# A change to a kernel

A Trainium2 kernel in raw Bass. Each change is traced through the code before it is run; then its result is given, and at the end why.

## The inputs

From the reference program:

~~~python
D_MODEL = 1024
BATCH = 1
SEQ = 512
DEPTH = 1
DN_HEADS = 4
DN_HEAD_DIM = 128
DN_WIDTH = DN_HEADS * DN_HEAD_DIM
DN_CONV = 5
DN_CHUNK = 64
N_DIR = 2
SWA_Q_HEADS = 8
SWA_KV_HEADS = 2
SWA_HEAD_DIM = 64
SWA_WIDTH = SWA_Q_HEADS * SWA_HEAD_DIM
SWA_KV_WIDTH = SWA_KV_HEADS * SWA_HEAD_DIM
WINDOW = 128
BLOCK = 128
ROPE_THETA = 10000.0
EPS = 1e-6
MIX_WIDTH = DN_WIDTH + SWA_WIDTH
SPLITS = (DN_WIDTH, DN_WIDTH, DN_WIDTH, DN_WIDTH, N_DIR * DN_HEADS, N_DIR * DN_HEADS,
          SWA_WIDTH, SWA_KV_WIDTH, SWA_KV_WIDTH, SWA_WIDTH)
IN_WIDTH = 4 * DN_WIDTH + 2 * N_DIR * DN_HEADS + 2 * SWA_WIDTH + 2 * SWA_KV_WIDTH
MIX_WIDTH_2 = D_MODEL
ATT_WIDTH = MIX_WIDTH_2 // 2
GMLP_WIDTH = MIX_WIDTH_2 - ATT_WIDTH
ATT_HEAD_DIM = 64
N_ATT_HEADS = ATT_WIDTH // ATT_HEAD_DIM
N_GMLP_GROUPS = 8
GMLP_GROUP_DIM = GMLP_WIDTH // N_GMLP_GROUPS
CHUNK = 128
Q_BLOCK = 128
D_FF = 2816
CONV_WIDTH = 3
Q_END = ATT_WIDTH
K_END = 2 * ATT_WIDTH
V_END = 3 * ATT_WIDTH
def setup_inputs(seed=0):
    out = dict(first_inputs(seed))
    for name, value in second_inputs(seed + 1).items():
        if name != "x":
            out[name + "_2"] = value
    return out
def setup_inputs(seed=0):
    import zlib
    import numpy as np
    out = dict(_drawn_inputs(seed))
    spreads = {}
    factors = {'norm_w': 3.627,
     'dn_out_norm_w': 5.81,
     'swa_q_norm_w': 8.0,
     'swa_k_norm_w': 8.0,
     'swa_sinks': 8.0,
     'norm_mix_g_2': 3.922,
     'gmlp_norm_g_2': 31.745,
     'norm_ffn_g_2': 13.064,
     'conv_b_2': 27.709,
     'norm_final_g_2': 21.596,
     'b_spatial_2': 4.2,
     'b_forget_2': 3.957}
    for name, (base, spread) in spreads.items():
        noise = np.random.default_rng([zlib.crc32(name.encode()), seed]).standard_normal(out[name].shape)
        drawn = base * np.exp(spread * noise) if base else spread * noise
        out[name] = __import__('jax').numpy.asarray(drawn.astype(out[name].dtype))
    for name, factor in factors.items():
        out[name] = (out[name] * factor).astype(out[name].dtype)
    return out
~~~

## The kernel

This version passes the check below. Parts that the changes do not touch are left out, as marked.

~~~python
import math
import numpy as np
import concourse.bass as bass
from concourse import mybir
F32 = mybir.dt.float32
F32R = mybir.dt.float32r
BF16 = mybir.dt.bfloat16
ALU = mybir.AluOpType
ACT = mybir.ActivationFunctionType
AX = mybir.AxisListType
KB = 1024
BASE = 16512
# ... lines 13 to 65 left out
def const_tile():
# ... lines 67 to 75 left out
    put("ones", 1.0)
# ... lines 77 to 106 left out
    def then_inc(self, sem, n):
        return self
# ... lines 109 to 112 left out
class Mark:
# ... lines 114 to 116 left out
    def up(self, key):
        self.n += 1
        assert self.value.setdefault(key, self.n) == self.n, (self.sem.name, key)
        return self.sem
    def at(self, key):
        return self.sem, self.value.get(key, 1)
# ... lines 123 to 125 left out
    def wait_ge(self, sem, value):
        if self.seen.get(sem.name, 0) < value:
            self.seen[sem.name] = value
            self.e.wait_ge(sem, value)
class Ring:
    def __init__(self, emptied, held, at):
        self.emptied, self.held, self.at = emptied, held, at
    def over(self, ids):
        self.ids, self.i = list(ids), 0
    def take(self, key, by, hold=False):
# ... lines 136 to 139 left out
        assert key not in self.at, key
        self.at[key] = (b, self.emptied[b])
# ... lines 142 to 146 left out
def program(nc, x, xt, wflat, cfd, ppd, prd, wsd, tbd, seld, out):
    psum = [nc.alloc_psum_tensor(f"bank{i}", [128, 512], F32) for i in range(8)]
    def sb(name, shape, dt, kb):
        return nc.alloc_sbuf_tensor_at(name, shape, dt, offset=BASE + int(round(kb * KB)))
    NS = 4
    RAW = [sb(f"raw{i}", [128, 1024], F32, 4 * i) for i in range(NS)]
    WH = [sb(f"wh{i}", [128, 1024], F32R, 16 + 4 * i) for i in range(NS)]
    WL = [sb(f"wl{i}", [128, 1024], F32R, 32 + 4 * i) for i in range(NS)]
    C0 = 48
    CT = sb("consts", [128, NCF], F32, C0)
    PT_ = sb("pparams", [128, NPP], F32, C0 + 12)
    RT = sb("rparams", [128, NPR], F32, C0 + 13.125)
    GAIN = sb("gain", [128, 1024], F32, C0 + 16.25)
    NUb = sb("nub", [128, 128], BF16, C0 + 20.25)
    IDb = sb("idb", [128, 128], BF16, C0 + 20.75)
    M3 = sb("m3", [128, 384], F32, C0 + 21)
    CE = sb("ceps", [128, 2], F32, C0 + 22.5)
    small_at = [C0 + 22.625]
    def small(name, cols, shape=None):
        t = sb(name, shape or [128, cols], F32, small_at[0])
        small_at[0] += ((cols * 4 + 31) // 32 * 32) / KB
        assert small_at[0] <= C0 + 28
        return t
    Z0 = C0 + 28
    def zb(name, shape, dt, kb):
        n = 1
        for s in shape[1:]:
            n *= s
        assert kb + n * (2 if dt == BF16 else 4) / KB <= 131.8, name
        return sb(name, shape, dt, Z0 + kb)
    def cf(name, i=0):
        a, w = CF[name]
        return CT[:, a + 128 * i:a + 128 * (i + 1)] if name == "LM" else CT[:, a:a + w]
# ... lines 180 to 189 left out
    XT = zb("xt", [128, 8, 512], F32, 48)
    RB = zb("rb", [128, 512], F32, 116)
    XS1 = zb("xs1", [128, 4, 1024], F32, 88)
    QK = zb("qk", [128, 8, 512], F32, 48)
    VC = zb("vc", [128, 4, 512], F32, 64)
# ... lines 195 to 200 stand in the diff
    R1 = zb("r1", [128, 512], F32, 122)
    R2 = zb("r2", [128, 512], F32, 124)
    SQQ = zb("sqq", [128, 4, 512], F32, 72)
    SQK = zb("sqk", [128, 4, 128], F32, 80)
    TURN = {what: zb("turn" + what, [128, 2, 4, 64], F32, at) for what, at in (("q", 118), ("k", 120))}
    QHL = [sb(f"qhl{h}", [128, 512], F32R, 2 * h) for h in range(8)]
# ... lines 207 to 209 left out
    SS = [small(f"ss{i}", 4) for i in range(3)]
# ... lines 211 to 214 left out
    BETA, NBETA, NGC, GG, SPA, SPB, GC, GL, EG, EGL, EL, NBEG = (g4(n) for n in (
# ... lines 216 to 219 left out
    SSK = small("ssk", 8, [128, 4, 2])
# ... lines 221 to 231 left out
    def work(i, *at):
        at = dict(zip(("XZ", "DD", "MR", "DT"), at))
# ... lines 234 to 250 left out
    WORK = [work(0, *four_at(zb, 32)), work(1, *four_at(sb, 16)), work(2, *four_at(sb, 32)),
            work(3, (zb, (112, 124)), two_at(zb, 108), two_at(sb, C0 + 16.25), two_at(zb, 104))]
# ... lines 253 to 257 left out
    SCAN = [dict(VB=zb("vb0", [128, 512], F32, 68), KD=zb("kd0", [128, 512], F32, 36),
                 VN=zb("vn0", [128, 512], F32, 40), S=zb("s0", [128, 512], F32, 112)),
            dict(VB=zb("vb1", [128, 512], F32, 70), KD=zb("kd1", [128, 512], F32, 46),
                 VN=zb("vn1", [128, 512], F32, 66), S=zb("s1", [128, 512], F32, 124))]
    WS = sb("ws", [128, 8, 128], F32, C0 + 3)
    TB = sb("tb", [128, 896], F32, C0 + 7)
    SEL = sb("sel", [96, 8, 128], BF16, C0 + 7)
    C3 = sb("c3", [96, 512], BF16, C0 + 10.5)
# ... lines 266 to 302 left out
    def mark(name):
        marks.append(Mark(nc, name))
        return marks[-1]
    const_set = mark("const_set")
    w_hi, w_lo, dense = mark("w_hi"), mark("w_lo"), mark("dense")
# ... lines 308 to 314 stand in the diff
    proj = mark("proj")
    inv_p, inv_a, inv_v, inv_g = mark("inv_p"), mark("inv_a"), mark("inv_v"), mark("inv_g")
    scan_p, scan_a, scan_v, scan_g = mark("scan_p"), mark("scan_a"), mark("scan_v"), mark("scan_g")
    swa_p, swa_a, swa_v, swa_g = mark("swa_p"), mark("swa_a"), mark("swa_v"), mark("swa_g")
    dn_a, dn_v, dn_g = mark("dn_a"), mark("dn_v"), mark("dn_g")
    resid = mark("resid")
    fg_p, fg_a, fg_v = mark("fg_p"), mark("fg_a"), mark("fg_v")
    fa_p, fa_a, fa_v, fa_g, fa_l = mark("fa_p"), mark("fa_a"), mark("fa_v"), mark("fa_g"), mark("fa_l")
    qk_hi, qk_lo, v_lo = mark("qk_hi"), mark("qk_lo"), mark("v_lo")
    gm_p, gm_a, gm_v, gm_g = mark("gm_p"), mark("gm_a"), mark("gm_v"), mark("gm_g")
    ffn_a, ffn_v, act_hi, act_lo = mark("ffn_a"), mark("ffn_v"), mark("act_hi"), mark("act_lo")
    fin_a, fin_v, fin_g = mark("fin_a"), mark("fin_v"), mark("fin_g")
# ... lines 327 to 350 left out
    G, BI = Ring(emptied, held, BANK), Ring(emptied, held, BANK)
    do = lambda *a: ORDER.append(a)
    issued = [NS, 0]
    last_split = [27]
    def w_ahead(u):
        u = min(u, last_split[0], NU - 1)
        while issued[1] <= u:
# ... lines 358 to 360 left out
            do("prep", issued[1])
# ... lines 362 to 365 left out
    def split(which, tb, half):
        G.take((which, tb, half), (x_lo, (which, tb, half)))
        do("split", which, tb, half)
# ... lines 369 to 384 left out
    G.over(range(8))
    do("begin")
    issued[1] = 1
    for k in range(8):
        if k < 2:
            do("prep_half", k)
        do("x_split", k)
        if k % 2:
            w_ahead(k // 2)
    for tb in range(4):
        do("stat", 0, tb)
        do("scale", 0, tb)
    do("masks")
    for u0, by in ((U_Q, lambda tb: (proj, ("q", tb))), (U_KV, lambda tb: (proj, ("v", tb)))):
        for tb in range(4):
            G.take(("tok", u0, tb), by(tb))
        for i in range(4):
# ... lines 402 to 406 left out
            if u0 == U_KV:
                do("rope_sq", i)
# ... lines 409 to 411 left out
        if u0 == U_Q:
            do("rope_tables")
            G.take("rb", (norm_a, "rb"))
            do("rms_row")
    def qk_norm():
        for j in range(8):
            G.take(("qsum", j), (qk_a, ("ln", j)))
            do("qsum", j)
            yield
        for j in range(8):
            do("qexp", j)
# ... lines 423 to 429 left out
    def gates():
# ... lines 431 to 433 left out
        do("gate2")
        yield
    def rope_turn(ids):
        for i in ids:
            G.take(("rope", i), (rope_v, ("lo", i, 1)))
            do("rope_t", i)
            yield
    def invert(cb):
# ... lines 442 to 449 left out
        do("inv_m", cb)
# ... lines 451 to 456 left out
        do("inv_mt", cb)
# ... lines 458 to 463 left out
        for lvl in range(1, 7):
            take(("x", lvl), (inv_v, ("x", cb, lvl)))
            do("inv_x", cb, lvl)
            if lvl == 2:
                do("inv_tri", cb)
            if lvl == 4:
                do("inv_causal", cb)
# ... lines 471 to 473 left out
            do("inv_d", cb, lvl)
# ... lines 475 to 477 left out
        do("inv_x7", cb)
# ... lines 479 to 483 left out
    def swa():
        pieces = 32
        for n in range(pieces + 2):
# ... lines 487 to 497 left out
            if 0 <= n - 2 < pieces:
                do("swa_o", n - 2)
# ... lines 500 to 503 left out
    for j in range(12):
# ... lines 505 to 509 left out
        if j < 9:
            do("conv_rms", j)
            do("conv_copy", j)
        if j:
            do("conv", j - 1)
            do("silu", j - 1)
        if j == 0:
            do("gate_dt")
        if j == 2:
            do("gate_beta")
        if j >= 9:
            do("conv_rms", j)
# ... lines 522 to 526 left out
        if 2 <= j <= 9:
            do("square", j - 2)
        if j in (1, 4):
            step(g2)
    do("conv", 11)
    do("silu", 11)
    G.over((0, 1, 2, 3))
    g1 = in_turn(qk_norm(), *(g for i in range(4) for g in (rope_turn((i,)), to_tokens("v", (i,)))), rope_turn((4,)), to_tokens("k"))
    PREP = {(0, 2): U_SZ + 2, (1, 1): U_SZ + 3, (1, 3): U_Z, (2, 2): U_Z + 1, (3, 0): U_Z + 2, (4, 0): U_Z + 3}
    def tok_pieces(u0, name):
        ids, i = G.ids, G.i
        G.over((0, 1, 2, 3))
        for tb in range(4):
            G.take(("tok", u0, tb), (proj, (name, tb)))
        G.ids, G.i = ids, i
        for n in range(16):
            k, tb = n // 4, n % 4
            do("tok_b", u0, k, "n0", SLOT0, 512, tb)
            if (u0 - U_SZ + k, tb) in PREP:
                w_ahead(PREP[u0 - U_SZ + k, tb])
            if k == 3 and u0 == U_SZ:
                do("tok_end", u0, tb)
# ... lines 549 to 556 stand in the diff
    BI.over((4,))
    gi = [invert(cb) for cb in range(4)]
    gs = swa()
    decays = [(cb, d) for cb in EARLY + LATE for d in range(2)]
    for n in tok_pieces(U_Z, "z"):
# ... lines 562 to 567 left out
        if 7 <= n < 15:
            do("inv_mb", *decays[n - 7])
        if n in (12, 14):
            step(gi[EARLY[n // 2 - 6]])
        if n == 13:
            BANK[("swa", 5)] = (5, emptied[5])
            G.over((6, 7))
            step(gs)
    assert not step(g1)
    for b in (4, 6, 7):
        BANK[("swa", b)] = (b, emptied[b])
    BI.over((0, 1, 2, 3))
# ... lines 580 to 593 left out
    for g in gi:
        assert not step(g)
# ... lines 596 to 600 left out
    BI.over(range(8))
    G = BI
    def take_at(b, key, by):
        BI.over((b,))
# ... lines 605 to 656 left out
    do("z_gain")
# ... lines 658 to 664 left out
    BI.over((2, 4))
    split("m1", 0, 1)
    split("m1", 1, 1)
    scan_qs(1, 3)
    scan_vn(1, 3)
    BI.over((0, 2))
    split("m1", 2, 1)
    split("m1", 3, 1)
# ... lines 673 to 679 left out
    BI.over((2, 4, 0, 1))
# ... lines 681 to 910 left out
    for tb in range(4):
        do("down_last", tb)
        do("finish", tb)
    do("end")
    def x_at(X, which, tb, half):
        slot = slot_of[which]
        a, d_ = slot[half * 4], slot[half * 4 + 2]
        ts = slice(tb * 128, (tb + 1) * 128)
        if slot[half * 4 + 3] == a + 3:
            return X[:, a:a + 4, ts]
        return X[:].rearrange("p (a b) n -> p a b n", b=2)[:, a // 2:d_ // 2 + 1:(d_ - a) // 2, :, ts]
# ... lines 922 to 934 left out
    def sync_engine(e):
        on = On(e)
# ... lines 937 to 949 left out
        def begin():
# ... lines 951 to 972 left out
        def b2_load():
# ... lines 974 to 977 left out
            on.wait_ge(*rope_v.at("ko"))
# ... lines 979 to 995 left out
        def finish(tb):
# ... lines 997 to 1001 left out
        return dict(begin=begin, load=load, x_again=x_again, b2_load=b2_load, twice=twice, gain=gain, finish=finish, end=end)
    def pool_engine(e):
        on = On(e)
        def prep(u):
            n = widths[u]
            on.wait_ge(*w_hi.at(u))
            if u == U_F:
                lo = slice(32, 40)
                wh, raw = (t_[:].rearrange("p (k c) -> p k c", c=128)[:, :, lo] for t_ in (WH[u % NS], RAW[u % NS]))
                e.tensor_tensor(wh, raw, wh.bitcast(F32), ALU.subtract).then_inc(w_lo.up(u), 1)
                return
            e.tensor_tensor(WL[u % NS][:, 0:n], RAW[u % NS][:, 0:n], WH[u % NS][:, 0:n].bitcast(F32), ALU.subtract).then_inc(w_lo.up(u), 1)
        def prep_half(k):
            on.wait_ge(*w_hi.at(0 if k else "first"))
# ... lines 1016 to 1021 stand in the diff
            on.wait_ge(*inv_v.at(("mb0", cb, d)))
            e.tensor_tensor(h3(mb), h3(mb), bc4((cf("SL"), cf("SU"))[d]), ALU.mult).then_inc(inv_g.up(("mb1", cb, d)), 1)
            if d:
                on.wait_ge(*inv_g.at(("mb1", cb, 1)))
                both = W["MB"][0][:]
                e.tensor_tensor(both, both, mb, ALU.add).then_inc(inv_g.up(("mb", cb)), 1)
        def inv_first(cb):
            W = WORK[cb]
            on.wait_ge(*inv_g.at(("m", cb)))
            for d in range(2):
                e.tensor_tensor(h3(W["DD"][:, lower(d)]), h3(raw(cb)), bc4(cf("LM", d)), ALU.mult).then_inc(
                    inv_g.up(("dd", cb, 0, d)), 1)
        def inv_d(cb, lvl):
# ... lines 1035 to 1040 left out
        def inv_tri(cb):
# ... lines 1042 to 1045 left out
            for d in (1, 0):
                e.tensor_tensor(h3(MP[cb][:, d, :]), h3(raw(cb)), bc4(cf(("triL", "triU")[d])), ALU.mult).then_inc(
                    inv_g.up(("mp", cb, d)), 1)
        def inv_x7(cb):
            W = WORK[cb]
            on.wait_ge(*const_set.at("half"))
            for d in range(2):
# ... lines 1053 to 1055 left out
                e.tensor_tensor(h3(W["NH"][d][:]), h3(W["DT"][:, upper(d)].bitcast(F32)), bc4(HALF[:]), ALU.subtract).then_inc(
                    inv_g.up(("nh", cb, d)), 1)
        def inv_causal(cb):
            for d in range(2):
                at = h3(AT[cb][:, d, :])
                on.wait_ge(*inv_v.at(("a0", cb, d)))
                e.tensor_tensor(at, at, bc4(cf(("triU", "triL")[d])), ALU.mult).then_inc(inv_g.up(("a", cb, d)), 1)
        def inv_m(cb):
            r = h3(raw(cb))
            on.wait_ge(*inv_v.at(("m0", cb)))
            e.tensor_tensor(r, r, bc4(cf("ident")), ALU.add).then_inc(inv_g.up(("m", cb)), 1)
        def z_gain():
# ... lines 1068 to 1072 left out
        def swa_o(n):
# ... lines 1074 to 1101 left out
        def fa_low(j):
            on.wait_ge(*x_hi.at(("m2", j)))
            e.tensor_tensor(XL[:, j, :], ATT[:, j, :], XH[:, j, :].bitcast(F32), ALU.subtract).then_inc(fa_l.up(j), 1)
        def gm_w():
            on.wait_ge(s_b2, 48)
            for half in range(2):
                w4 = WS[:, 4 * half:4 * half + 4, :]
                e.tensor_tensor(w4, w4, bc4(cf("triU")), ALU.mult).then_inc(gm_g.up(("w", half)), 1)
        def gm_sq(n):
            on.wait_ge(*proj.at(("vg", n)))
            on.wait_ge(*fg_v.at("lo"))
            if n > 1:
                on.wait_ge(*gm_v.at(("ss", n - 2)))
            e.tensor_tensor(VSQ[n % 2][:], VG[:, n, :], VG[:, n, :], ALU.mult).then_inc(gm_g.up(("sq", n)), 1)
        def gm_gain(tb):
            on.wait_ge(*gm_v.at(("ss", 3)))
            on.wait_ge(s_params, 32)
            e.tensor_tensor(VG[:, tb, :], VG[:, tb, :], pr("gmlp_norm_g_2"), ALU.mult).then_inc(gm_g.up(("gain", tb)), 1)
        def finish(tb):
            if tb == 3:
# ... lines 1122 to 1128 stand in the diff
        def act(out_, in_, f, up, **k):
            return e.activation(out_, in_, f, **k).then_inc(up, 1)
        def begin():
            e.dma_start(RAW[0][:, 0:512], unit0[:, 0:512]).then_inc(s_w_first, 16)
            e.dma_start(PT_[:, 0:8], ppd[:, 0:8]).then_inc(s_gain, 16)
            e.dma_start(CT[:, 0:128], cfd[:, 0:128]).then_inc(s_ident, 16)
            on.wait_ge(*const_set.at("eps"))
            act(CE[:, 1:2], eps, ACT.Sqrt, norm_a.up("table"))
        def prep_half(k):
            on.wait_ge(*(s_w[0] if k else s_w_first, 16))
            act(WH[0][:, k * 512:(k + 1) * 512], RAW[0][:, k * 512:(k + 1) * 512], ACT.Copy, w_hi.up(0 if k else "first"))
        def x_split(k):
            on.wait_ge(s_gain, 16)
            on.wait_ge(s_xt[k], 16)
            act(XH[:, k, :], XT[:, k, :], ACT.Copy, x_hi.up(("n0", k)), scale=pp("norm_w", k))
# ... lines 1144 to 1147 left out
        def prep(u):
# ... lines 1149 to 1156 left out
        def stat(i, tb):
# ... lines 1158 to 1162 left out
            act(XS[:, tb, :], H[:, tb, :], ACT.Square, norm_a.up(("ss", i, tb)), accum_out=SS[i][:, tb:tb + 1])
            on.wait_ge(*norm_a.at(("ss", i, tb)))
            act(RS[i][:, tb:tb + 1], SS[i][:, tb:tb + 1], ACT.Sqrt, norm_a.up(("rms", i, tb)), bias=eps, scale=1.0 / D)
        def split(which, tb, half):
# ... lines 1167 to 1175 left out
        def conv_copy(j):
            b, _ = BANK[("ch", U_CH + j)]
            dst = QK[:, j, :] if j < 8 else VC[:, j - 8, :]
            on.wait_ge(*conv_v.at((j, 0)))
            on.wait_ge(s_params, 32)
            act(dst, psum[b][:, :], ACT.Copy, conv_a.up(j), scale=pp("dn_conv_w", j * 5 + 2))
        def silu(j):
            dst = QK[:, j, :] if j < 8 else VC[:, j - 8, :]
            on.wait_ge(*conv_v.at((j, 4)))
            act(dst, dst, ACT.Silu, conv_s.up(j))
# ... lines 1186 to 1192 stand in the diff
            act(SL8[j][:], psum[b][:, :], ACT.Ln, qk_a.up(("ln", j)), bias=eps)
        def qexp(j):
            on.wait_ge(*qk_a.at(("ln", j)))
            on.wait_ge(*const_set.at("lnq"))
            act(SL8[j][:], SL8[j][:], ACT.Exp, qk_a.up(("exp", j)), scale=-0.5, bias=LNQ[:] if j < 4 else 0.0)
        def to_tok(what, cb):
            b, _ = BANK[(what, cb)]
            on.wait_ge(*tok_p.at((what, cb)))
            on.wait_ge(*qk_v.at(7))
            act((VT if what == "v" else KT)[:, cb, :], psum[b][:, :], ACT.Copy, tok_a.up((what, cb)))
        def gate1():
# ... lines 1204 to 1208 left out
            for d in range(2):
                act(BETA[:, d], bl[:, d], ACT.Exp, gate_a.up(("beta", d)), scale=-1.0)
            on.wait_ge(*gate_v.at("abs"))
            act(SPB[:], SPB[:], ACT.Exp, gate_a.up("exp"), scale=-1.0)
            on.wait_ge(*gate_a.at("exp"))
            act(SPB[:], SPB[:], ACT.Ln, gate_a.up("ln"), bias=1.0)
        def gate2():
# ... lines 1216 to 1220 left out
        def rope_sq(tb):
            on.wait_ge(*proj.at(("q", tb)))
            act(SQQ[:, tb, :], SWR[:, tb, 128:640], ACT.Square, rope_a.up(("sq", tb)))
        def rope_root(tb):
            on.wait_ge(*rope_v.at(("ss", tb)))
            act(SSQ[:, tb, :], SSQ[:, tb, :], ACT.Sqrt, rope_a.up(("root", tb)), bias=eps, scale=1.0 / 64)
        def rope_keys():
            on.wait_ge(*proj.at(("k", 3)))
            act(SQK[:], SWR[:, :, 0:128], ACT.Square, rope_a.up("sqk"))
            on.wait_ge(*rope_v.at("ssk"))
            act(SSK[:], SSK[:], ACT.Sqrt, rope_a.up("rootk"), bias=eps, scale=1.0 / 64)
# ... lines 1232 to 1247 left out
        def tok_end(u0, tb):
# ... lines 1249 to 1251 left out
            r = dict(scale=RS[0][:, tb:tb + 1])
# ... lines 1253 to 1273 left out
        def inv_decay(cb, d):
# ... lines 1275 to 1278 left out
            act(ee, ee, ACT.Exp, inv_a.up(("ee", cb, d)), scale=-1.0)
# ... lines 1280 to 1291 left out
        def inv_d(cb, lvl):
# ... lines 1293 to 1297 left out
        def swa_e(n):
# ... lines 1299 to 1301 left out
            act(PM[n % 2][:, 0:nk], PM[n % 2][:, 0:nk], ACT.Exp, swa_a.up(("p", n)), bias=MX[:, qb, h:h + 1], scale=-1.0,
# ... lines 1303 to 1312 left out
        def kd_first(d):
# ... lines 1314 to 1317 left out
            for h in range(4):
                act(hs(SCAN[d]["KD"], h), hs(KT[:, cb, :], h), ACT.Copy, scan_a.up(("kd", d) if h == 3 else ("kd", d, h)),
                    scale=EGL[:, d, cb, h:h + 1])
# ... lines 1321 to 1333 left out
        def scan_oq(d, r):
            if o_first(d, r):
# ... lines 1336 to 1338 left out
                for h in range(4):
                    act(hs(O[:, cb, :], h), hs(psum[b], h), ACT.Copy, scan_a.up(("oq", d, r) if h == 3 else ("oq", d, r, h)),
                        scale=EG[:, d, cb, h:h + 1])
        def dn_sq(cb):
# ... lines 1343 to 1346 left out
            on.wait_ge(*dn_a.at(("sq", cb, 3)))
# ... lines 1348 to 1360 left out
        def gelu(u0, tb):
# ... lines 1362 to 1364 left out
            if u0 == U_U2:
                on.wait_ge(*gm_v.at(("ss", 3)))
            act(X[:, tb, :], psum[b][:, :], ACT.Gelu_apprx_tanh, proj.up((name, tb)))
        def qk2(j, what):
# ... lines 1369 to 1374 left out
            for i, half in ((0, slice(0, 64)), (1, slice(64, 128))):
                act(X[j % 2][half, i, :], psum[b][half, :], ACT.Copy, qk_hi.up((name, j, i)), scale=1.0 if what else 0.125)
# ... lines 1377 to 1401 left out
        def gm_root():
            on.wait_ge(*gm_v.at(("ss", 3)))
            act(VSS[:], VSS[:], ACT.Sqrt, gm_a.up("root"), bias=eps, scale=1.0 / 64)
        def up_post(j):
            for half, T_, c in ((0, TA, j), (1, TGG, 22 + j)):
# ... lines 1407 to 1413 left out
                act(T_[j % 2][:], psum[b][:, :], ACT.Identity, ffn_a.up((j, half)), scale=pp("conv_w_2", 88 + c), bias=pp("conv_b_2", c))
# ... lines 1415 to 1423 left out
        def finish(tb):
            for n in range(2):
                on.wait_ge(*fin_v.at(("h", tb, n)))
                on.wait_ge(*dense.at((U_DOWN - 1, 0)))
                act(OUT[:, tb, n * 512:(n + 1) * 512], H[:, tb, n * 512:(n + 1) * 512], ACT.Square, fin_a.up(("sq", tb, n)),
                    accum_out=SF[:, tb, n:n + 1])
            on.wait_ge(*fin_v.at(("ss", tb)))
            act(SF[:, tb, 2:3], SF[:, tb, 2:3], ACT.Sqrt, fin_a.up(("rms", tb)), bias=eps, scale=1.0 / D)
            if tb == 3:
                on.wait_ge(*fin_g.at("hg"))
                on.wait_ge(*fin_v.at(("r", 3)))
                act(OUT[:, 3, 0:512], HG[:], ACT.Copy, fin_a.up("out"), scale=SF[:, 3, 2:3])
# ... lines 1436 to 1439 left out
        return dict(begin=begin, x_split=x_split, rms_row=rms_row, prep=prep, prep_half=prep_half, stat=stat, split=split, conv_copy=conv_copy, silu=silu, square=square, qsum=qsum, qexp=qexp, to_tok=to_tok,
                    gate1=gate1, gate2=gate2, rope_sq=rope_sq, rope_root=rope_root, rope_keys=rope_keys, rope_t=rope_t, tok=tok, tok_end=tok_end, z_silu=z_silu, inv_decay=inv_decay, inv_mr=inv_mr,
                    inv_x=inv_x, inv_d=inv_d, swa_e=swa_e, swa_t=swa_t, kd_first=kd_first, scan_v=scan_vn, scan_av=scan_av, scan_oq=scan_oq,
                    dn_sq=dn_sq, forget=forget, cum_a=cum_a, gelu=gelu, qk2=qk2, fa_exp=fa_exp, fa_t=fa_t, fa_o=fa_o_, fa_split=fa_split,
                    gm_root=gm_root, up_post=up_post,
                    a_prep=a_prep, finish=finish)
    def vector_engine(e):
        on = On(e)
        def tt(out_, a, b, op, up):
            return e.tensor_tensor(out_, a, b, op).then_inc(up, 1)
        def ts(out_, a, s1, s2, op0, up, *op1):
            return e.tensor_scalar(out_, a, s1, s2, op0, *op1).then_inc(up, 1)
        def stt(out_, a, s, b, op0, op1, up):
            return e.scalar_tensor_tensor(out_, a, s, b, op0, op1).then_inc(up, 1)
        def begin():
            e.memset(CE[:, 0:1], EPS).then_inc(const_set.up("eps"), 1)
            e.memset(ZERO[:], 0.0).then_inc(const_set.up("zero"), 1)
        def x_split(k):
            on.wait_ge(*x_hi.at(("n0", k)))
            stt(XL[:, k, :], XT[:, k, :], pp("norm_w", k), XH[:, k, :].bitcast(F32), ALU.mult, ALU.subtract, x_lo.up(("n0", k)))
        def scale(i, tb):
# ... lines 1461 to 1468 left out
        def split(which, tb, half):
            b, _ = BANK[(which, tb, half)]
            on.wait_ge(*x_hi.at((which, tb, half)))
            tt(x_at(XL, which, tb, half), x_from(b, which), x_at(XH, which, tb, half).bitcast(F32), ALU.subtract,
               x_lo.up((which, tb, half)))
        def masks():
            on.wait_ge(s_const, 16)
            on.wait_ge(s_ident, 16)
            ts(NUb[:], cf("SU"), NEG, None, ALU.mult, const_set.up("nu"))
            ts(M3[:, 0:128], cf("SL"), NEG, None, ALU.mult, const_set.up("m3a"))
            e.memset(M3[:, 128:256], 0.0).then_inc(const_set.up("m3b"), 1)
# ... lines 1480 to 1485 stand in the diff
        def conv_rms(j):
            p = psum[BANK[("ch", U_CH + j)][0]]
            on.wait_ge(*norm_a.at("rb"))
            on.wait_ge(*dense.at((U_CH + j, 0)))
            tt(p[:, :], p[:, :], RB[:], ALU.mult, conv_v.up((j, 0)))
        def conv(j):
            b, _ = BANK[("ch", U_CH + j)]
            dst = QK[:, j, :] if j < 8 else VC[:, j - 8, :]
            on.wait_ge(*conv_a.at(j))
            for n, i in enumerate((0, 1, 3, 4)):
                lo, hi, sh = max(0, 2 - i), min(T, T + 2 - i), i - 2
                if n:
# ... lines 1498 to 1503 stand in the diff
        def gate_dt():
            dch = lambda ap: ap.rearrange("p c (d h) -> p d c h", d=2)
            dl = dch(BD[:, :, 8:16])
            on.wait_ge(*proj.at(("bd", 3)))
            on.wait_ge(s_params, 32)
# ... lines 1509 to 1513 left out
        def gate_beta():
            on.wait_ge(*gate_a.at(("beta", 1)))
            ts(BETA[:], BETA[:], 1.0, None, ALU.add, gate_v.up("b1"))
# ... lines 1517 to 1519 left out
            ts(NBETA[:], BETA[:], -1.0, None, ALU.mult, gate_v.up("nbeta"))
            on.wait_ge(*gate_v.at("abs"))
            ts(SPA[:], SPA[:], 0.0, None, ALU.max, gate_v.up("pos"))
# ... lines 1523 to 1529 left out
        def gate2():
# ... lines 1531 to 1536 left out
            tt(EGL[:], GL[:], GC[:], ALU.subtract, gate_v.up("egl"))
            ts(NGC[:], GC[:], -1.0, None, ALU.mult, gate_v.up("ngc"))
# ... lines 1539 to 1543 left out
        def rope_tables():
            on.wait_ge(s_const, 16)
            on.wait_ge(s_params, 32)
            cs, sn = (cf(n).rearrange("p (t d) -> p t d", d=64) for n in ("cos", "sin"))
            for what in "qk":
                w = pr(f"swa_{what}_norm_w").unsqueeze(1).broadcast_to([128, 4, 64])
                t_ = TURN[what]
                tt(t_[:, 0], cs, w, ALU.mult, rope_v.up((what, "cos")))
                for o, i in HALVES:
                    tt(t_[:, 1, :, o:o + 32], sn[:, :, o:o + 32], w[:, :, i:i + 32], ALU.mult, rope_v.up((what, "sin", o)))
        def rope_sq(tb):
            on.wait_ge(*rope_a.at(("sq", tb)))
            e.tensor_reduce(SSQ[:, tb, :], SQQ[:, tb, :].rearrange("p (h d) -> p h d", d=64), AX.X, ALU.add).then_inc(
                rope_v.up(("ss", tb)), 1)
        def rope_root(tb):
            on.wait_ge(*rope_a.at(("root", tb)))
            e.reciprocal(SSQ[:, tb, :], SSQ[:, tb, :]).then_inc(rope_v.up(("r", tb)), 1)
        def rope(tb):
# ... lines 1562 to 1564 left out
            on.wait_ge(*rope_v.at(("r", tb)))
            tt(x, x, SSQ[:, tb, :].unsqueeze(2).broadcast_to([128, 8, 64]), ALU.mult, rope_v.up(("s", tb)))
            on.wait_ge(*rope_v.at(("s", tb)))
            tt(r1, x, table(0), ALU.mult, rope_v.up(("c", tb)))
            for o, i in HALVES:
                tt(r2[:, :, o:o + 32], x[:, :, i:i + 32], table(1)[:, :, o:o + 32], ALU.mult, rope_v.up(("sn", tb, o)))
            on.wait_ge(*rope_v.at(("sn", tb, 32)))
            tt(x.rearrange("p (i g) d -> p g i d", g=2), r1.rearrange("p (g i) d -> p g i d", g=2),
               r2.rearrange("p (g i) d -> p g i d", g=2), ALU.add, rope_v.up(("qo", tb)))
        def rope_keys():
            on.wait_ge(*rope_a.at("sqk"))
            e.tensor_reduce(SSK[:], SQK[:].rearrange("p t (h d) -> p t h d", d=64), AX.X, ALU.add).then_inc(rope_v.up("ssk"), 1)
        def rope_k():
# ... lines 1578 to 1580 left out
            e.reciprocal(SSK[:], SSK[:]).then_inc(rope_v.up("rk"), 1)
            on.wait_ge(*rope_v.at("rk"))
            tt(krows, krows, SSK[:].unsqueeze(3).broadcast_to([128, 4, 2, 64]), ALU.mult, rope_v.up("sk"))
            on.wait_ge(*rope_v.at("sk"))
            tt(r1, krows, table(0), ALU.mult, rope_v.up("ck"))
            for o, i in HALVES:
                tt(r2[:, :, :, o:o + 32], krows[:, :, :, i:i + 32], table(1)[:, :, :, o:o + 32], ALU.mult, rope_v.up(("snk", o)))
            on.wait_ge(*rope_v.at(("snk", 32)))
            tt(krows, r1, r2, ALU.add, rope_v.up("ko"))
        def rope_t(i):
            b, _ = BANK[("rope", i)]
            for g in range(2):
                rows = slice(64 * g, 64 * g + 64)
                on.wait_ge(*rope_a.at(("hi", i, g)))
                if i < 4:
                    q = QHL[4 * g + i]
                    tt(q[64 - 64 * g:128 - 64 * g, :], psum[b][rows, :], q[rows, :].bitcast(F32), ALU.subtract, rope_v.up(("lo", i, g)))
                else:
                    for half in range(2):
                        at = slice(64 * half, 64 * half + 64)
                        tt(KLL[g][at, :], psum[b][rows, :], KHH[g][at, :].bitcast(F32), ALU.subtract,
                           rope_v.up(("lo", i, g) if half else ("lo2", i, g)))
# ... lines 1603 to 1609 left out
        def inv_mb(cb, d):
# ... lines 1611 to 1622 left out
        def inv_m(cb):
# ... lines 1624 to 1630 left out
        def inv_mt(cb):
# ... lines 1632 to 1640 left out
        def inv_d(cb, lvl):
# ... lines 1642 to 1652 left out
        def inv_x7(cb):
# ... lines 1654 to 1665 left out
        def swa_s(n):
# ... lines 1667 to 1671 left out
            on.wait_ge(*const_set.at("nsink"))
# ... lines 1673 to 1679 left out
        def swa_o(n):
# ... lines 1681 to 1715 left out
                    e.tensor_copy(hs(W["S"], h), hs(psum[b], h)).then_inc(up, 1)
# ... lines 1717 to 1749 left out
        def tok(u0, i, which, ks, n):
# ... lines 1751 to 1753 left out
            if i == 3 and u0 == U_V2:
                for tb in range(4):
# ... lines 1756 to 1759 left out
                    tt(v4[:, :, 1, 0:64], p4[:, :, 1], v4[:, :, 1, 64:128].bitcast(F32), ALU.subtract, v_lo.up((tb, 1)))
        def resid_(u0, tb, n):
            add_h(u0, tb, n, (u0 + 3, tb))
        def fa_const():
            on.wait_ge(*rope_v.at("ko"))
            e.memset(C3[:], 0.0).then_inc(fg_v.up("c3"), 1)
        def forget():
# ... lines 1767 to 1773 left out
            ts(LF[:], LF[:], 0.0, None, ALU.min, fg_v.up("neg"))
            on.wait_ge(*fg_v.at("neg"))
            on.wait_ge(*fg_a.at("ln"))
            tt(LF[:], LF[:], LG[:], ALU.subtract, fg_v.up("lf"))
        def cum_b():
# ... lines 1779 to 1785 left out
            tt(LG[:], LF[:], hi, ALU.subtract, fg_v.up("d1"))
# ... lines 1787 to 1791 left out
            tt(LG[:], LG[:], LF[:], ALU.subtract, fg_v.up("d2"))
# ... lines 1793 to 1796 left out
        def qk2(j, what):
# ... lines 1798 to 1801 left out
            if what == 0:
                q = QS[j % 2]
                on.wait_ge(*qk_hi.at(("q", j, 0)))
                stt(q[64:128, 0, :], top, 0.125, q[0:64, 0, :].bitcast(F32), ALU.mult, ALU.subtract, qk_lo.up(("q", j, 0)))
                on.wait_ge(*qk_hi.at(("q", j, 1)))
                stt(q[0:64, 1, :], bot, 0.125, q[64:128, 1, :].bitcast(F32), ALU.mult, ALU.subtract, qk_lo.up(("q", j)))
            else:
                k, l = KH2[j % 2], KL2[j % 2]
                on.wait_ge(*qk_hi.at(("k", j, 0)))
                tt(l[0:64, 0, :], top, k[0:64, 0, :].bitcast(F32), ALU.subtract, qk_lo.up(("k", j, 0)))
                on.wait_ge(*qk_hi.at(("k", j, 1)))
                tt(l[64:128, 1, :], bot, k[64:128, 1, :].bitcast(F32), ALU.subtract, qk_lo.up(("k", j)))
# ... lines 1814 to 1822 left out
        def fa_t(n):
# ... lines 1824 to 1827 left out
            tt(pt_at(PTL, qb), pt_from(n), pt_at(PTH, qb).bitcast(F32), ALU.subtract, fa_v.up(("pt", n)))
# ... lines 1829 to 1833 left out
        def fa_last():
            on.wait_ge(*x_hi.at(("m2", 3)))
            tt(XL[:, 3, :], ATT[:, 3, :], XH[:, 3, :].bitcast(F32), ALU.subtract, x_lo.up(("m2", 3)))
        def gm_sum(n):
            on.wait_ge(*gm_g.at(("sq", n)))
            e.tensor_reduce(VSS[:, n, :], VSQ[n % 2][:].rearrange("p (g n) -> p g n", g=8), AX.X, ALU.add).then_inc(gm_v.up(("ss", n)), 1)
# ... lines 1840 to 1867 left out
        def a_prep(k):
            on.wait_ge(*act_hi.at(k))
            tt(AL[k % NA][:], AC[:, k, :], AH[k % NA][:].bitcast(F32), ALU.subtract, act_lo.up(k))
        def finish(tb):
# ... lines 1872 to 1877 left out
            on.wait_ge(*fin_a.at(("sq", tb, 1)))
            tt(rr, SF[:, tb, 0:1], SF[:, tb, 1:2], ALU.add, fin_v.up(("ss", tb)))
            on.wait_ge(*fin_a.at(("rms", tb)))
            e.reciprocal(rr, rr).then_inc(fin_v.up(("r", tb)), 1)
            on.wait_ge(*fin_v.at(("r", tb)))
            on.wait_ge(s_gain, 64)
# ... lines 1884 to 1890 stand in the diff
                    fa_norm=fa_norm, fa_t=fa_t, fa_o=fa_o_, fa_last=fa_last, gm_sum=gm_sum, gm_rec=gm_rec, gm_norm=gm_norm, gm=gm, up_post=up_post, a_prep=a_prep,
                    finish=finish)
    def tensor_engine(e):
        on = On(e)
        def mm(o, l, r_, start, stop, part=False):
            return e.matmul(o, l, r_, start=start, stop=stop, skip_group_check=part)
        def mm3(o, lh, ll, rh, rl, start, stop):
            mm(o, lh, rh, start, False)
            mm(o, lh, rl, False, False)
            return mm(o, ll, rh, False, stop)
        def tr(o, in_):
            return e.transpose(o, in_, cf("ident")[0:in_.shape[0], 0:in_.shape[0]])
# ... lines 1903 to 1907 left out
        def split(which, tb, half):
# ... lines 1909 to 1939 left out
        def narrow(which):
# ... lines 1941 to 1943 left out
            for k in range(8):
# ... lines 1945 to 1947 left out
                mm(p[:, :], WH[u % NS][:, c], XH[:, k, :], k == 0, False)
                t = mm(p[:, :], WH[u % NS][:, c], XL[:, k, :], False, k == 7)
# ... lines 1950 to 1983 left out
        def begin():
            on.wait_ge(*const_set.at("zero"))
            for _ in range(3):
                mm(psum[7][:, :], ZERO[:, 0:128], ZERO[:], True, True)
# ... lines 1988 to 2015 left out
                    on.wait_ge(*x_lo.at(("n2", tb, k // 4)))
                c = slice(k * 128, (k + 1) * 128)
                t = mm3(p[:, tsl], WH[u % NS][:, c], WL[u % NS][:, c], XH[:, k, tsl], XL[:, k, tsl], k == 0, k == 7)
            if half:
                t.then_inc(dense.up((u, 0)), 1)
# ... lines 2021 to 2028 stand in the diff
                on.wait_ge(*conv_s.at(11))
            else:
                on.wait_ge(*qk_v.at(7))
            for h in range(4):
                t = tr(hs(p, h), (VC[:, h, cb * 128:(cb + 1) * 128] if what == "v" else QK[:, 4 + h, cb * 128:(cb + 1) * 128]))
            t.then_inc(tok_p.up((what, cb)), 1)
        def gate2():
# ... lines 2036 to 2038 left out
            mm(p[:, 0:16], cf("triU"), fl(GG[:, 0]), True, True)
            mm(p[:, 16:32], cf("triL"), fl(GG[:, 1]), True, True)
            mm(p[:, 32:64], cf("ones"), GG[:].rearrange("p d c h -> p (d c h)"), True, True).then_inc(gate_p.up("sum"), 1)
        def rope_t(i):
            p = bank(("rope", i))
            for tb in range(4):
                on.wait_ge(*rope_v.at("ko" if i == 4 else ("qo", tb)))
# ... lines 2046 to 2055 left out
        def inv_k(cb):
            cs = slice(cb * 128, (cb + 1) * 128)
            p = bank(("inv", cb, "k"))
            on.wait_ge(*qk_v.at(7))
            for h in range(4):
                t = mm(hs(p, h), QK[:, 4 + h, cs], QK[:, 4 + h, cs], True, True)
            t.then_inc(inv_p.up(("k", cb)), 1)
        def inv_q(cb):
            cs = slice(cb * 128, (cb + 1) * 128)
            p = bank(("inv", cb, "q"))
            for h in range(4):
                t = mm(hs(p, h), QK[:, 4 + h, cs], QK[:, h, cs], True, True)
            t.then_inc(inv_p.up(("q", cb)), 1)
        def inv_mt(cb):
# ... lines 2070 to 2074 left out
        def wide(p, l, r_, h):
            c = slice(h * 128, h * 128 + (192 if h < 3 else 128))
            return mm(p[:, c], sub(l, h), r_[:, c], True, True, True)
        def inv_x(cb, lvl):
# ... lines 2079 to 2082 left out
            for h in range(4):
                n = 128 if h == 3 else 192 if lvl < 6 else 256
                t = mm(p[:, h * 128:h * 128 + n], sub(W["MR"], h), mixed(W["DT"], 1 << lvl, h, n), True, True, True)
            t.then_inc(inv_p.up(("x", cb, lvl)), 1)
        def inv_d(cb, lvl):
# ... lines 2088 to 2095 left out
        def inv_x7(cb):
            W = WORK[cb]
            for d in range(2):
# ... lines 2099 to 2101 left out
                for h in range(4):
                    t = mm(hs(p, h), MP[cb][:, d, h * 128:(h + 1) * 128], sub(W["DT"][:, upper(d)], h).bitcast(F32), True, True)
# ... lines 2104 to 2113 left out
        def swa_s(n):
# ... lines 2115 to 2120 left out
            else:
                p = bank(("swa", 5))
                on.wait_ge(*rope_v.at(("lo", 4, 1)))
            for K, last in ((KHH[g], False), (KLL[g], True)):
                t = mm(p[:, 0:nk], QHL[h][:, qb * 128:(qb + 1) * 128], K[:, k0 * 128:k0 * 128 + nk], not last, last)
# ... lines 2126 to 2137 left out
        def swa_o(n):
# ... lines 2139 to 2204 left out
        def fa_s(n):
# ... lines 2206 to 2209 left out
            if n < 2:
                bank(("fa", FA_S[n]))
                on.wait_ge(*fg_v.at("sel"))
                on.wait_ge(*const_set.at("id"))
# ... lines 2214 to 2222 left out
            mm(p[:, nk - 128:nk], IDb[:], NUb[:], False, True, True).then_inc(fa_p.up(("s", n)), 1)
# ... lines 2224 to 2279 left out
        return dict(begin=begin, split=split, ch=ch, narrow=narrow, ch_part=ch_part, tok=tok, tok_first=tok_first, tok_a=tok_a, tok_b=tok_b, last0=last0, last=last, pair=pair, qsum=qsum, to_tok=to_tok,
                    gate2=gate2, rope_t=rope_t, inv_decay=inv_decay, inv_k=inv_k, inv_q=inv_q, inv_mt=inv_mt, inv_x=inv_x, rms_row=rms_row,
                    inv_d=inv_d, inv_x7=inv_x7, inv_t=inv_t, swa_s=swa_s, swa_t=swa_t, swa_o=swa_o, scan_ks=scan_ks, scan_qs=scan_qs, scan_v=scan_vn,
# ... lines 2283 to 2313 left out
        at, w = PP[name]
# ... lines 2315 to 2324 left out
    return dict(x=x, xt=np.ascontiguousarray(x[0].T), wflat=pack_weights(mats), cf=const_tile(), pp=pp, pr=pr, ws=ws,
                tb=tri_big(), sel=sel_tile())
# ... lines 2327 to 2339 left out
~~~

## The check

Each version is built for the chip and then run in the instruction-level simulator with its race detector on. The run must end, and the outputs must be finite and agree with the reference within bounds. A version can fail by a data race, a semaphore race, a deadlock, NaN or inf, wrong values, a read of memory that it has not written, or a refusal by the build. The simulator fills memory that was never written with NaN and refuses most reads of bytes that still belong to an earlier tile. The race detector takes semaphore waits and drains, with what follows from them, as order. Queue order serves between TensorE's matmuls and transposes, except in the row-tile case below; on another engine it does not order a compute instruction's write after an earlier compute instruction's read, whatever the distance. It also counts as data races, when nothing orders them, two engines on one PSUM bank and 32-partition quadrant, reads included; two matmuls from different row tiles of one tiling mode into one bank and quadrant; and two Pool instructions in which different Q7 cores both read or both write the same 16 partitions, the cores being counted from each operand's start partition. A wait on an engine's compute instruction covers its earlier compute instructions. Most reads of SBUF or PSUM bytes last written under another tensor's name are refused, padding included.

## Change 1, to the kernel above

~~~diff
--- before.py
+++ after.py
@@ -195,6 +195,10 @@
     KT = zb("kt", [128, 4, 512], F32, 72)
     VT = zb("vt", [128, 4, 512], F32, 80)
     SL8 = [zb(f"sl{j}", [128, 512], F32, 72 + 2 * j) for j in range(8)]
+    SQH = [zb(f"sqh{j}", [128, 512], F32R, 32 + 2 * j) for j in range(8)]
+    ONES = sb("onesr", [128, 128], F32R, small_at[0])
+    assert small_at[0] + 0.5 <= C0 + 28
+    SQL = [zb(f"sql{j}", [128, 512], F32R, 72 + 2 * j) for j in range(8)]
     MIX = zb("mix", [128, 4, 1024], F32, 88)
     SWR = zb("swr", [128, 4, 640], F32, 104)
     SV = zb("sv", [128, 4, 128], F32, 114)
@@ -308,7 +312,7 @@
     norm_a, norm_v, norm_p = mark("norm_a"), mark("norm_v"), mark("norm_p")
     turned, x_hi, x_lo = mark("turned"), mark("x_hi"), mark("x_lo")
     conv_a, conv_v, conv_s = mark("conv_a"), mark("conv_v"), mark("conv_s")
-    qk_p, qk_a, qk_v = mark("qk_p"), mark("qk_a"), mark("qk_v")
+    qk_p, qk_a, qk_v, qk_g, sq_v = mark("qk_p"), mark("qk_a"), mark("qk_v"), mark("qk_g"), mark("sq_v")
     tok_p, tok_a = mark("tok_p"), mark("tok_a")
     gate_p, gate_a, gate_v = mark("gate_p"), mark("gate_a"), mark("gate_v")
     rope_p, rope_a, rope_v = mark("rope_p"), mark("rope_a"), mark("rope_v")
@@ -549,8 +553,11 @@
             if k == 3 and u0 == U_Z:
                 do("tok_end", u0, tb)
             yield n
-    G.over((6, 7, 5, 4))
+    G.over((6, 7, 4, 5))
     for n in tok_pieces(U_SZ, "sz"):
+        if n < 4:
+            do("sq_low", 2 * n)
+            do("sq_low", 2 * n + 1)
         if 3 <= n < 9:
             step(g1, 2)
     G.over((6, 7, 5))
@@ -1016,6 +1023,10 @@
             cols = slice(k * 512, (k + 1) * 512)
             e.tensor_tensor(WL[0][:, cols], RAW[0][:, cols], WH[0][:, cols].bitcast(F32), ALU.subtract).then_inc(
                 w_lo.up(0 if k else "first"), 1)
+        def square(j):
+            on.wait_ge(*conv_s.at(j))
+            on.wait_ge(*rope_v.at(("ss", 3) if j < 4 else "ssk"))
+            e.tensor_tensor(SL8[j][:], QK[:, j, :], QK[:, j, :], ALU.mult).then_inc(qk_g.up(j), 1)
         def inv_mb(cb, d):
             W = WORK[cb]
             mb = W["MB"][d][:]
@@ -1122,7 +1133,7 @@
                 on.wait_ge(*fin_v.at(("h", 3, 0)))
                 on.wait_ge(s_gain, 64)
                 e.tensor_tensor(HG[:], H[:, 3, 0:512], GAIN[:, 0:512], ALU.mult).then_inc(fin_g.up("hg"), 1)
-        return dict(finish=finish, prep=prep, prep_half=prep_half, inv_mb=inv_mb, inv_m=inv_m, inv_mt=inv_first, inv_d=inv_d, inv_tri=inv_tri, inv_x7=inv_x7, inv_causal=inv_causal, z_gain=z_gain, swa_o=swa_o,
+        return dict(finish=finish, square=square, prep=prep, prep_half=prep_half, inv_mb=inv_mb, inv_m=inv_m, inv_mt=inv_first, inv_d=inv_d, inv_tri=inv_tri, inv_x7=inv_x7, inv_causal=inv_causal, z_gain=z_gain, swa_o=swa_o,
                     vb_first=vb_first, scan_vb=scan_vb, scan_kd=scan_kd, gm_w=gm_w, gm_sq=gm_sq, gm_gain=gm_gain, fa_norm=fa_norm, fa_low=fa_low)
     def scalar_engine(e):
         on = On(e)
@@ -1186,7 +1197,7 @@
         def square(j):
             on.wait_ge(*conv_s.at(j))
             on.wait_ge(*rope_v.at(("ss", 3) if j < 4 else "ssk"))
-            act(SL8[j][:], QK[:, j, :], ACT.Square, qk_a.up(("sq", j)))
+            act(SQH[j][:], QK[:, j, :], ACT.Square, qk_a.up(("sq", j)))
         def qsum(j):
             b, _ = BANK[("qsum", j)]
             on.wait_ge(*qk_p.at(j))
@@ -1480,6 +1491,7 @@
             ts(M3[:, 256:384], cf("SU"), NEG, None, ALU.mult, const_set.up("m3"))
             e.tensor_copy(IDb[:], cf("ident")).then_inc(const_set.up("id"), 1)
             ts(HALF[:], cf("ident"), 0.5, None, ALU.mult, const_set.up("half"))
+            ts(ONES[:], cf("ones"), 1.0, None, ALU.mult, const_set.up("ones"))
             e.memset(LNQ[:], -0.5 * math.log(128.0)).then_inc(const_set.up("lnq"), 1)
             on.wait_ge(s_params, 32)
             ts(NSINK[:], pr("swa_sinks"), -1.0, None, ALU.mult, const_set.up("nsink"))
@@ -1498,6 +1510,10 @@
                     on.wait_ge(*conv_v.at((j, n)))
                 stt(dst[:, lo:hi], psum[b][:, lo + sh:hi + sh], pp("dn_conv_w", j * 5 + i), dst[:, lo:hi], ALU.mult, ALU.add,
                     conv_v.up((j, n + 1)))
+        def sq_low(j):
+            on.wait_ge(*qk_a.at(("sq", j)))
+            on.wait_ge(*qk_g.at(j))
+            tt(SQL[j][:], SL8[j][:], SQH[j][:].bitcast(F32), ALU.subtract, sq_v.up(j))
         def qexp(j):
             on.wait_ge(*qk_a.at(("exp", j)))
             tt(QK[:, j, :], QK[:, j, :], SL8[j][:], ALU.mult, qk_v.up(j))
@@ -1884,7 +1900,7 @@
             for n in range(tb // 3, 2):
                 c = slice(n * 512, (n + 1) * 512)
                 stt(OUT[:, tb, c], H[:, tb, c], rr, GAIN[:, c], ALU.mult, ALU.mult, fin_v.up(("out", tb, n)))
-        return dict(begin=begin, x_split=x_split, conv_rms=conv_rms, scale=scale, split=split, masks=masks, conv=conv, qexp=qexp, gate_dt=gate_dt, gate_beta=gate_beta, gate2=gate2, rope_tables=rope_tables, rope_sq=rope_sq,
+        return dict(begin=begin, x_split=x_split, conv_rms=conv_rms, scale=scale, split=split, masks=masks, conv=conv, sq_low=sq_low, qexp=qexp, gate_dt=gate_dt, gate_beta=gate_beta, gate2=gate2, rope_tables=rope_tables, rope_sq=rope_sq,
                     rope_root=rope_root, rope=rope, rope_keys=rope_keys, rope_k=rope_k, rope_t=rope_t, inv_decay=inv_decay, inv_mb=inv_mb, inv_q=inv_q, inv_m=inv_m,
                     inv_mt=inv_mt, inv_x=inv_x, inv_d=inv_d, inv_x7=inv_x7, inv_t=inv_t, swa_s=swa_s, swa_o=swa_o,
                     scan_ks=scan_ks, scan_s=scan_s, scan_oq=scan_oq, scan_out=scan_out, dn_mul=dn_mul, tok=tok, resid=resid_, fa_const=fa_const, forget=forget, cum_b=cum_b, qk2=qk2, fa_s=fa_s,
@@ -2021,8 +2037,11 @@
         def qsum(j):
             p = bank(("qsum", j))
             on.wait_ge(s_const, 16)
+            on.wait_ge(*const_set.at("ones"))
             on.wait_ge(*qk_a.at(("sq", j)))
-            mm(p[:, :], cf("ones"), SL8[j][:], True, True).then_inc(qk_p.up(j), 1)
+            mm(p[:, :], ONES[:], SQH[j][:], True, False)
+            on.wait_ge(*sq_v.at(j))
+            mm(p[:, :], ONES[:], SQL[j][:], False, True).then_inc(qk_p.up(j), 1)
         def to_tok(what, cb):
             p = bank((what, cb))
             if what == "v":
~~~

### Trace

1. The hunks, in order.
- Tiles: adds `SQH[j]` (F32R, zone 32 + 2j KiB), `ONES` (F32R, 128 × 128, at `small_at[0]`) with an assert, and `SQL[j]` (F32R, zone 72 + 2j, the bytes of `SL8[j]`).
- Marks: adds `qk_g` and `sq_v`.
- Order: the ring for the "sz" pieces goes from (6, 7, 5, 4) to (6, 7, 4, 5); `sq_low` 0..7 is issued at n = 0..3.
- Pool: new `square(j)`, writes `SL8[j]`, increments `qk_g`; added to the dict.
- ScalarE: `square(j)` writes `SQH[j]` in place of `SL8[j]`.
- VectorE `masks`: writes `ONES`, increments `const_set` under "ones".
- VectorE: new `sq_low(j)`, reads `SL8[j]` and `SQH[j]`, writes `SQL[j]`, increments `sq_v`; added to the dict.
- TensorE `qsum(j)`: two matmuls into one bank, with waits on "ones" and `sq_v`.

2. Where does `ONES` lie? `sb("onesr", [128, 128], F32R, small_at[0])` takes the current value of `small_at[0]` and does not advance it. The tile is 128 × 4 = 512 bytes per partition. The line stands among the zone tiles near line 199. No printed line up to that point calls `small`; lines 180 to 189 are left out, so call the value at that point A, at least C0 + 22.625 = 70.625 KiB. `ONES` covers [A, A + 512). The assert A + 0.5 <= 76 holds unless more than 4.875 KiB of small tiles precede it, so it does not guard the overlap.

3. What is allocated next from the same counter? The printed `SS = [small(f"ss{i}", 4) for i in range(3)]` at line 210 follows. Each takes (16 + 31) // 32 × 32 = 32 bytes, 96 in all. `SSK = small("ssk", 8, ...)` follows at line 220. Lines 207 to 209 and 211 to 219 are partly left out, so the exact offsets cannot be formed. The first `small` call after the new line starts at exactly A, whichever it is. If `SS` is first, `ss0`, `ss1`, `ss2` sit at A, A + 32, A + 64, and the next 416 bytes of `ONES` belong to the small tiles allocated after them, among the candidates `RS`, the `g4` gate tiles and `SSK`. `ONES` therefore shares all its bytes with tiles of other names.

4. Who writes and reads those bytes, in what order? The issue order is `stat 0, tb` and `scale 0, tb` for tb = 0..3, then `do("masks")`. In `stat`, ScalarE writes `accum_out=SS[i][:, tb:tb + 1]`, waits `norm_a.at(("ss", i, tb))`, and reads it into `RS[i][:, tb:tb + 1]`. In `masks`, VectorE runs `ts(ONES[:], cf("ones"), 1.0, None, ALU.mult, const_set.up("ones"))` after waiting only on `s_const` and `s_ident`. Is this write ordered against ScalarE's use of `ss0`? `scale(0, tb)` comes before it on VectorE and its body, lines 1461 to 1468, is left out. The sibling pattern `rope_root` waits on the root and takes a reciprocal in place. A wait on ("rms", 0, 3) would cover ScalarE's earlier instructions, so no cross-engine race on `ss0` can be shown from the printed lines.

5. Is there a same-engine race in `masks`? If `scale` touches `RS[0]` on VectorE and `RS[0]` lies in the 512 bytes, the write of `ONES` follows a VectorE read with no printed wait on `norm_v`. The check does not take queue order as ordering a write after a read on VectorE. Both conditions rest on unseen lines, so this is a possible race and not an established one.

6. Follow the bytes after `masks`. Right after the `ONES` write, all of [A, A + 512) is last written under "onesr". Two outcomes cover the cases. Any small tile there that was written before `masks` and is read afterwards is read under the wrong name: `tok_end` has `scale=RS[0][:, tb:tb + 1]`, issued well after `masks`. Any small tile there that is written after `masks` takes the bytes away from `ONES`. Then `mm(p[:, :], ONES[:], SQH[j][:], True, False)` reads all 512 bytes. With `SS` taking only 96 bytes, the remaining 416 hold tiles of one kind or the other, and either kind ends in a read of bytes last written under another tensor's name, on every schedule.

7. `SQL` over `SL8`. Pool writes `SL8[j]`; `sq_low` waits `qk_g.at(j)` and `qk_a.at(("sq", j))`, reads `SL8[j]`, writes `SQL[j]` over the same elements in one instruction. TensorE waits `sq_v.at(j)` and reads under "sql". ScalarE `qsum` waits `qk_p.at(j)`, which rides on the second matmul, then writes `SL8[j]` whole with Ln; `qexp` reads it as "sl". Each read follows a write under its own name. For j = 0 the bytes are 72..74, for j = 7 they are 86..88.

8. Pool `square(j)` over `SQQ` (72..80) and `SQK` (80..82). It waits ("ss", 3) for j < 4 and "ssk" otherwise, the marks of the VectorE reductions that last read those tiles. It reads `QK[:, j, :]` after `conv_s.at(j)`. All operands are SBUF fp32 from partition 0, so each core keeps its own partitions. The later in-place `qexp` write of `QK` is ordered through `qk_a`, `qk_p`, `sq_v` and `qk_g`.

9. `SQH` at zone 32..48. It ends where `QK` begins at 48. The printed tenants are `WORK[0]` at 32 and the `SCAN` tiles at 36, 40, 46, used later. `WORK[0]` is first written in the "z" pieces; the waits of the VectorE `inv_mb` are left out. `XH` and `XL` are not printed, so an overlap with them cannot be tested.

10. Deadlock? `square` runs for j − 2 = 0..7 in the conv loop; `sq_low` 0..7 is issued at n = 0..3, and at n = 3 it precedes `step(g1, 2)`, the first `qsum`. Every producer is issued ahead of its consumer. The `up` counts follow issue order: `qk_g` 1..8, `sq_v` 1..8.

11. Accumulation and banks. The first matmul starts the group, the second stops it, 512 fp32 columns in one bank, with no other TensorE instruction between them. `qsum` 0..7 takes banks 6, 7, 4, 5, 6, 7, 4, 5; `take` records the emptying mark for each bank. Swapping 4 and 5 alters only which key receives which bank. F32R outputs from `act` and `tt` already occur for `WH` and `XL`; `ts` into F32R is a 4-byte SBUF write, and the Trainium skill does not say more on it.

12. Weighing. The `SQL`/`SL8` alias, the Pool waits, the marks and the banks close on printed lines. `ONES` does not: the counter is left unmoved and later small tiles occupy its bytes. A write-after-read race at the `ONES` write is possible, depending on the unseen `scale` and on which tiles lie in range, and it would occur earlier. The foreign-name read is certain on every schedule, at `RS[0]` after `masks` or at the first `qsum` matmul. The version is expected to fail with a refused read of bytes that belong to another tile, with a data race as the second candidate.

Verdict before the run: it reads memory that it has not written, or goes out of bounds (chance of passing: 10 in 100).

### Result

The version failed with a data race.

~~~text
RaceCondition: Single-core race (core 0)
WRITE(onesr_95) without proper synchronization with prior op WRITE(rs0_129) which is DVE instruction #11, but this WRITE is only synchronized with DVE instructions through #1.
Prior Instruction I-2040 : DVE Reciprocal wait:S[norm_a]>=3 out=[dt.float32@rs0_129_set:[[4, 128], [1, 1]]] in=[dt.float32@rs0_129_set:[[4, 128], [1, 1]]]  update:S[norm_v]++1
Current Instruction I-2055 : DVE TensorScalarPtr out=[dt.float32r@onesr_95_set:[[128, 128], [1, 128]]] in=[dt.float32@consts_61_set+640:[[2304, 128], [1, 128]], 1] op0=AluOpType.mult reverse0=False op1=AluOpType.bypass reverse1=False apply_transpose=False is_tensor_scalar_addr=False is_scalar_tensor_tensor=False is_tensor_tensor_scan=False negate_second_output=False  update:S[const_set]++1
Prior Instruction Traceback:
  File
~~~

## Trying a fix

Steps 2, 3 and 5 found it: the `ONES` write (`onesr_95`, I-2055) is synchronized with DVE only through #1, while I-2040, DVE #11, writes `rs0_129` in the same bytes. The `ONES` line must move `small_at[0]` past its 512 bytes, keeping the planned region.

~~~diff
--- before.py
+++ after.py
@@ -198,5 +198,6 @@
     SQH = [zb(f"sqh{j}", [128, 512], F32R, 32 + 2 * j) for j in range(8)]
     ONES = sb("onesr", [128, 128], F32R, small_at[0])
-    assert small_at[0] + 0.5 <= C0 + 28
+    small_at[0] += 0.5
+    assert small_at[0] <= C0 + 28
     SQL = [zb(f"sql{j}", [128, 512], F32R, 72 + 2 * j) for j in range(8)]
     MIX = zb("mix", [128, 4, 1024], F32, 88)
~~~

Every later `small` tile now starts 512 bytes higher, so none shares bytes with `ONES`, and both the race and the later foreign-name reads disappear. The region holds 5.375 KiB and part of its tenants stand in left-out lines, so the assert in `small` may refuse the total. The unprinted neighbours of `SQH` at zone 32 to 48 are a second, smaller risk. The repair likely passes. Chance of passing: 73 in 100.

The patched version passed the check.

The run confirms that moving the counter removes the race and that the small tiles still fit; the version was not run on a chip. The patch cures the fault: `ONES` and `rs0` no longer share bytes, no wait is added, and the whole change stays. It gives up 512 bytes of the small region. The forecast's worries about that total and about the neighbours of `SQH` did not come true.

## Why change 1 failed

The deciding rule comes from the check and the message: queue order serves between TensorE's matmuls and transposes, except in the check's row-tile case, and the message shows that it did not order these two VectorE writes to the same bytes. They need a wait or a drain, or what follows from them, as order. `masks` waits on `s_const` and `s_ident` before it writes `ONES`, and neither covers the reciprocal, likely from `scale(0, 0)`. In the kernel before the change, `masks` also followed `scale` with no such wait, but it wrote no byte of `rs0`.

A chip would be harmed in either order, as the code settles: the write puts 1.0 over `rs0`, which `tok_end` later takes as `scale=RS[0][:, tb:tb + 1]`, and where a reciprocal's result lands last it replaces an element of `ONES` that `qsum` reads (not run).

The trace in hindsight. Step 5 named the race, then left it open: "Both conditions rest on unseen lines, so this is a possible race and not an established one." Step 12 ranked it below the foreign-name read, although it granted that the race would occur earlier. Once both conditions hold, the race does not depend on the schedule, because the detector goes by waits.

The printed code made both conditions likely. `stat` leaves a `Sqrt` in `RS[i]` that `tok_end` uses as a scale, so a VectorE reciprocal likely lies between them, as step 4 hinted. `SS` takes only 96 of the 512 bytes, and `RS` is its companion. The `ONES` write precedes every read in step 6, so it deserved first rank.

The two outcomes of step 6 do not cover the cases. A tile may also have its last use before `masks`, or its first write after the last `qsum`. So the "certain on every schedule" of step 12 did not follow from the printed lines; it needed the place of `RS[0]`, which only the message shows.

Step 5 called it a write after a read. The reciprocal works in place, so it both reads and writes `rs0`, and the message reports a write after its write. The failing run stopped before the read fault of step 6 could show. The patched version lacks that fault too, since the same line removes the overlap.

To carry over. When a new tile is placed at an allocator's counter without advancing it, list the tiles allocated next and test the new tile's first write against their earlier accesses, those on the same engine included. For a compute write off TensorE that no wait or drain orders, directly or through others, the race is met before any later read under a foreign name.
